# A change to a kernel

A Trainium2 kernel in Tile. Each change is traced through the code before it is run; then its result is given, and at the end why.

## The inputs

From the reference program:

~~~python
D_MODEL = 1024
BATCH = 1
SEQ = 512
DEPTH = 1
DEC_BATCH = 1
DEC_SEQ = 2048
PAST_LEN = 128
POOL_WINDOWS = (2, 4, 8, 16)
POOL_GROUPS = len(POOL_WINDOWS)
POOL_WIDTH = D_MODEL // 2
POOL_GROUP_DIM = POOL_WIDTH // POOL_GROUPS
N_HEADS = 8
QK_NOPE_DIM = 64
QK_ROPE_DIM = 32
QK_HEAD_DIM = QK_NOPE_DIM + QK_ROPE_DIM
V_HEAD_DIM = 64
Q_LORA_RANK = 256
KV_LORA_RANK = 128
ATTN_WIDTH = N_HEADS * V_HEAD_DIM
MIX_WIDTH = POOL_WIDTH + ATTN_WIDTH
IN_PROJ_WIDTH = POOL_WIDTH + Q_LORA_RANK + KV_LORA_RANK + QK_ROPE_DIM
Q_BLOCK = 128
ROPE_THETA = 10000.0
D_FF = 2816
CONV_WIDTH = 3
EPS = 1e-6
kernel_name = 'hymba_pool_mla_convffn_encoder'
_drawn_inputs = setup_inputs
def setup_inputs(seed: int = 0) -> dict:
    key = jax.random.key(seed)
    ks = jax.random.split(key, 20)
    f32 = jnp.float32
    def normal(k, shape, scale):
        return jax.random.normal(k, shape, f32) * scale
    def gain(k, shape):
        return 1.0 + 0.02 * jax.random.normal(k, shape, f32)
    return {
        'x_prompt': normal(ks[0], (BATCH, SEQ, D_MODEL), 1.0),
        'x_sample': normal(ks[1], (DEC_BATCH, DEC_SEQ, D_MODEL), 1.0),
        'norm_mix_g': gain(ks[2], (DEPTH, D_MODEL)),
        'w_in': normal(ks[3], (DEPTH, D_MODEL, IN_PROJ_WIDTH), D_MODEL ** -0.5),
        'q_norm_g': gain(ks[4], (DEPTH, Q_LORA_RANK)),
        'w_uq': normal(ks[5], (DEPTH, Q_LORA_RANK, N_HEADS * QK_HEAD_DIM), Q_LORA_RANK ** -0.5),
        'kv_norm_g': gain(ks[6], (DEPTH, KV_LORA_RANK)),
        'w_ukv': normal(ks[7], (DEPTH, KV_LORA_RANK, N_HEADS * (QK_NOPE_DIM + V_HEAD_DIM)), KV_LORA_RANK ** -0.5),
        'w_pool': normal(ks[8], (DEPTH, POOL_GROUPS, POOL_GROUP_DIM, POOL_GROUP_DIM), POOL_GROUP_DIM ** -0.5),
        'pool_scale': gain(ks[9], (DEPTH, POOL_WIDTH)),
        'w_out': normal(ks[10], (DEPTH, MIX_WIDTH, D_MODEL), MIX_WIDTH ** -0.5),
        'norm_ffn_g': gain(ks[11], (DEPTH, D_MODEL)),
        'w_up': normal(ks[12], (DEPTH, D_MODEL, 2 * D_FF), D_MODEL ** -0.5),
        'conv_w': normal(ks[13], (DEPTH, CONV_WIDTH, 2 * D_FF), CONV_WIDTH ** -0.5),
        'conv_b': normal(ks[14], (DEPTH, 2 * D_FF), 0.02),
        'w_down': normal(ks[15], (DEPTH, D_FF, D_MODEL), D_FF ** -0.5),
        'final_norm_g': gain(ks[16], (D_MODEL,)),
    }
def setup_inputs(seed=0):
    import zlib
    import numpy as np
    out = dict(_drawn_inputs(seed))
    spreads = {}
    factors = {'norm_mix_g': 4.712,
     'q_norm_g': 8.0,
     'kv_norm_g': 8.0,
     'pool_scale': 4.962,
     'norm_ffn_g': 13.149,
     'conv_b': 13.503,
     'final_norm_g': 8.164}
    for name, (base, spread) in spreads.items():
        noise = np.random.default_rng([zlib.crc32(name.encode()), seed]).standard_normal(out[name].shape)
        drawn = base * np.exp(spread * noise) if base else spread * noise
        out[name] = jnp.asarray(drawn.astype(out[name].dtype))
    for name, factor in factors.items():
        out[name] = (out[name] * factor).astype(out[name].dtype)
    return out
~~~

## The kernel

This version passes the check below. Parts that the changes do not touch are left out, as marked.

~~~python
import math
from contextlib import ExitStack
import numpy as np
import concourse.bass as bass
import concourse.tile as tile
from concourse import bass_isa, mybir
from concourse.masks import make_identity
from concourse._compat import with_exitstack
F16 = mybir.dt.float16
F32 = mybir.dt.float32
F32R = mybir.dt.float32r
I32 = mybir.dt.int32
AF = mybir.ActivationFunctionType
ALU = mybir.AluOpType
AX = mybir.AxisListType
PSUM = bass.MemoryType.PSUM
DRAM = bass.MemoryType.DRAM
P = 128
D = 1024
KT = D // P
POOL_W = 512
# ... lines 22 to 35 left out
LN_SHIFT = math.log(2.0 ** 14)
SCORE_SCALE = 1.0 / math.sqrt(QKD)
VW = 130
# ... lines 39 to 41 left out
def encoder(ctx, tc, ins, outs, seq_names=("x_prompt", "x_sample")):
# ... lines 43 to 46 left out
    for name, out in zip(seq_names, outs):
        s = ins[name].shape[1]
        seqs.append(dict(x=ins[name][0], y=out[0], S=s, base=base, name=name))
        base += s
    NTOK = base
    DFF = ins["w_down"].shape[1]
    NF = DFF // P
    cpool = ctx.enter_context(tc.tile_pool(name="const", bufs=1))
    dram = ctx.enter_context(tc.tile_pool(name="dram", bufs=1, space=DRAM))
    def tp(name, bufs, side="left", **kw):
        return tc.tile_pool(name=name, bufs=bufs, side=side, reuse_waits="tile", **kw)
    def small(shape, name, dt=F32, p=cpool, **kw):
        return p.tile(shape, dt, name=name, **kw)
    ident = small([P, P], "ident")
# ... lines 61 to 69 stand in the diff
        n_scale[0] += 1
        i = n_scale[0]
        if p is cpool:
            tags = [f"p2c{i}", f"p2s{i}", f"p2i{i}"]
        else:
            tags = ["p2c", f"p2s{n}", f"p2i{n}"]
        c = p.tile([P, n], F32, name=f"p2c{i}", tag=tags[0], bufs=bufs)
        s = p.tile([P, n], F32, name=f"p2s{i}", tag=tags[1], bufs=bufs)
        inv = p.tile([P, n], F32, name=f"p2i{i}", tag=tags[2], bufs=bufs)
        dve.tensor_scalar(out=c, in0=m, scalar1=1e-30, scalar2=1e30, op0=ALU.max, op1=ALU.min)
        dve.tensor_scalar(out=c.bitcast(I32), in0=c.bitcast(I32), scalar1=0x7F800000, scalar2=None,
                          op0=ALU.bitwise_and)
        dve.tensor_scalar(out=inv, in0=c, scalar1=pow2(1 - k), scalar2=None, op0=ALU.mult)
        dve.reciprocal(s, inv)
# ... lines 84 to 91 left out
    def recip(name, a, k=1.0, p=cpool):
        o = p.tile(list(a.shape), F32, name=name)
        if k != 1.0:
            dve.tensor_scalar(out=o, in0=a, scalar1=1.0 / k, scalar2=None, op0=ALU.mult)
            dve.reciprocal(o, o)
        else:
            dve.reciprocal(o, a)
        return o
    def split(hi, lo, src, scale=1.0):
        splits((hi, lo, src, scale))
    def splits(*parts):
        for hi, _, src, scale in parts:
            if isinstance(scale, float):
                act.activation(hi, src, AF.Copy, scale=scale)
            else:
                act.activation(hi, src, AF.Identity, scale=scale)
        for hi, lo, src, scale in parts:
            if isinstance(scale, float) and scale == 1.0:
                dve.tensor_tensor(out=lo, in0=src, in1=hi, op=ALU.subtract)
            else:
                dve.scalar_tensor_tensor(out=lo, in0=src, scalar=scale, in1=hi, op0=ALU.mult, op1=ALU.subtract)
    def scale_in_place(src, scale):
        dve.tensor_scalar(out=src, in0=src, scalar1=scale, scalar2=None, op0=ALU.mult)
    def split_by_pool(hi, lo, src, scale):
        if scale is not None:
            scale_in_place(src, scale)
        act.activation(hi, src, AF.Copy)
        pool.tensor_tensor(out=lo, in0=src, in1=hi, op=ALU.subtract)
    def rsqrt_steps(p, t, name):
        n = t.shape[-1]
        r = p.tile([P, n], F32, name=f"r_{name}", tag=f"rs_r{n}")
        pool.tensor_tensor(out=r, in0=t, in1=neg_half[:, :n], op=ALU.pow)
        yield r
# ... lines 125 to 128 left out
        yield r
# ... lines 130 to 154 left out
    def load_head(s, h):
        S = s["S"]
        i = 0 if s is seqs[0] else 1
# ... lines 158 to 167 left out
    gT = small([P, 23], "gT")
    ctab = small([P, 4, 2 * NF], "ctab")
    chunks = []
    for s in seqs:
        n = s["S"] // CT
        for c in range(n):
            chunks.append(dict(s=s, c=c, a0=c * CT, last=c == n - 1, id=f"{s['name'][2]}{c}"))
    NC = len(chunks)
    with tp("wA", 1) as wA, tp("pA", 2) as pA, tc.manual_schedule():
# ... lines 177 to 182 left out
        gs = small([P, 19], "gs")
        edge = wA.tile([P, 4, 2 * HALO], F32, name="edge")
        def load_x(k):
# ... lines 186 to 189 left out
            ch["xt"] = pA.tile([P, NT, D], F32, name=f"x_{ch['id']}", tag="xt")
# ... lines 191 to 198 left out
        def norm_sq(p, src, name, xn, steps=None):
            ssq = p.tile([P, NT], F32, name=f"ssq_{name}", tag="ssq")
            for t in range(NT):
                if steps:
                    next(steps)
                if xn is src:
# ... lines 205 to 207 left out
                act.activation(junk, src[:, t, :], AF.Square, accum_out=ssq[:, t:t + 1])
# ... lines 209 to 212 left out
        def norm_steps(p, src, name, xn, ssq, by_act=False):
            dve.tensor_scalar(out=ssq, in0=ssq, scalar1=1.0 / D, scalar2=EPS, op0=ALU.mult, op1=ALU.add)
            steps = rsqrt_steps(p, ssq, name)
            yield next(steps)
            r = next(steps)
            if by_act:
                dve.tensor_scalar(out=r, in0=r, scalar1=1024.0, scalar2=None, op0=ALU.mult)
                for t in range(NT):
                    act.activation(xn[:, t, :], src[:, t, :], AF.Identity, scale=r[:, t:t + 1])
# ... lines 222 to 227 left out
        def norm_T(ps, xn, hT, name, kp, g0):
            tpt = ps.tile([P, 2, CT], F32, name=f"tp_{name}{kp}", tag="mm" if ps is psM else "tp")
            for j in range(2):
                k = 2 * kp + j
                for t in range(NT):
                    pe.transpose(tpt[:, j, t * P:(t + 1) * P], xn[:, t, k * P:(k + 1) * P], ident)
# ... lines 234 to 240 left out
        raw = rawS_cm.enter_context(tp("rawS", 1, "right"))
# ... lines 242 to 245 left out
        w_uq_r = raw.tile([P, 2, H * QKD], F32, name="w_uq_r")
        w_ukv_r = raw.tile([P, H, 2, 64], F32, name="w_ukv_r")
        w_pl_r = raw.tile([P, 4, P], F32, name="w_pl_r")
        grow = raw.tile([23, P], F32, name="grow")
        crow = raw.tile([2 * NF, 4, P], F32, name="crow")
        am = raw.tile([P, 16], F32, name="am")
        amp = raw.tile([P, 8], F32, name="amp")
        amr = small([P, 16], "amr")
# ... lines 254 to 275 left out
        def amax(col, src, axis=AX.X, dst=None):
            d = am if dst is None else dst
            dve.tensor_reduce(d[:, col:col + 1], src, axis=axis, op=ALU.max, apply_absolute_value=True)
        def all_max(a, b):
            pool.partition_all_reduce(amr[:, a:b], am[:, a:b], channels=P, reduce_op=bass_isa.ReduceOp.max)
        gps = psL.tile([P, LATW], F32, name="gps", tag="lat")
        pe.transpose(gps[:, :23], grow, ident[:23, :23])
# ... lines 283 to 289 left out
        def w_lat_max(k):
            amax(k, w_lat_r[:, 2 * k:2 * k + 2, :], AX.XY, dst=amp)
# ... lines 292 to 316 left out
        def splits_lat():
            for kp in range(4):
# ... lines 319 to 321 left out
                if kp in (2, 3):
                    yield
# ... lines 324 to 329 left out
        amax(4, w_up_r[:, 0:2, :], AX.XY, dst=amp)
        for _ in rows:
            pass
        amax(5, w_up_r[:, 2:4, :], AX.XY, dst=amp)
        rawL_cm.close()
        def lat(k, ts, hook=None):
# ... lines 336 to 341 left out
            for t in ts:
# ... lines 343 to 346 left out
                ch["lps"].append(lp)
# ... lines 348 to 354 left out
            for t in ts:
                lp = ch["lps"][t]
                for j, (c0, c1) in enumerate(((0, QL), (QL, QL + KVL))):
                    junk = pA.tile([P, D], F32, name=f"junkl_{ch['id']}{t}{j}", tag="junk", bufs=1)
                    act.activation(junk[:, c0:c1], lp[:, c0:c1], AF.Square,
# ... lines 360 to 362 left out
        def lat_norm(k):
# ... lines 364 to 370 left out
            for t in range(NT):
                lp = ch["lps"][t]
                act.activation(latn[:, t, 0:QL], lp[:, 0:QL], AF.Identity, scale=r2[:, 2 * t:2 * t + 1])
                act.activation(latn[:, t, QL:QL + KVL], lp[:, QL:QL + KVL], AF.Identity,
                               scale=r2[:, 2 * t + 1:2 * t + 2])
# ... lines 376 to 384 left out
            pool.tensor_tensor(out=krr[:, :, 0:16], in0=krr[:, :, 0:16], in1=kt_[:, :, 0:16], op=ALU.subtract)
            pool.tensor_tensor(out=krr[:, :, 16:32], in0=krr[:, :, 16:32], in1=kt_[:, :, 16:32], op=ALU.add)
            ch["krr"] = krr
        def split_up(a, b):
            for k in range(a, b):
                hi, lo = (w_in_s[:, k, i, 0:POOL_W] for i in range(2))
                if k % 2:
                    split_by_pool(hi, lo, w_up_r[:, k, :], None)
                else:
                    split(hi, lo, w_up_r[:, k, :], swu[:, 0:1])
# ... lines 395 to 398 left out
        for k in range(2, 4):
            amax(4 + k, w_up_r[:, 2 * k:2 * k + 2, :], AX.XY, dst=amp)
# ... lines 401 to 408 left out
        for k in range(4):
            pe.transpose(cps[:, k, :], crow[:, k, :], ident[:2 * NF, :2 * NF])
# ... lines 411 to 415 left out
        uzc = small([P, NT, 2], "uzc")
        uzo = small([P, NT, 2], "uzo")
# ... lines 418 to 427 left out
        def upool(k, m):
# ... lines 429 to 442 left out
            if j == 1:
                act.activation(u[:, 2 * mp:2 * mp + 2, HALO:HALO + CT], ups, AF.Copy, scale=pow2(-21))
        def lat_T(k, part):
            ch = chunks[k]
            id_, latn, s, a0 = ch["id"], ch["latn"], ch["s"], ch["a0"]
            if part == 0:
                ch["lT"] = pA2.tile([P, 3, 2, CT], F16, name=f"lT_{id_}", tag="lT", bufs=2)
            lT = ch["lT"]
            t_ = psA.tile([P, 2, CT], F32, name=f"tl_{id_}{part}", tag="tp")
            if part == 0:
                for j in range(2):
                    for t in range(NT):
                        pe.transpose(t_[:, j, t * P:(t + 1) * P], latn[:, t, j * P:(j + 1) * P], ident)
# ... lines 456 to 458 left out
            for t in range(NT):
                pe.transpose(t_[:, 0, t * P:(t + 1) * P], latn[:, t, QL:QL + KVL], ident)
                pe.transpose(t_[:RD, 1, t * P:(t + 1) * P], ch["krr"][:, t, :], ident)
# ... lines 462 to 464 left out
        def keys_values(k, part):
            ch = chunks[k]
            id_, lT, s, a0 = ch["id"], ch["lT"], ch["s"], ch["a0"]
            if part == 0:
# ... lines 469 to 485 left out
        def queries(k):
# ... lines 487 to 503 left out
            dve.tensor_tensor(out=qa, in0=qps, in1=ch["rc"][:, 0:1, :].to_broadcast([P, 2, CT]), op=ALU.mult)
# ... lines 505 to 514 left out
        def pool_sums(k, u, eng):
            ch = chunks[k]
            c, last, id_ = ch["c"], ch["last"], ch["id"]
            W = CT + 2 * HALO
            bufs_ = [pA2.tile([P, 4, W], F32, name=f"s{id_}_{j}", tag=f"s{j}", bufs=1) for j in range(2)]
            cur, lo, hi = u, 0, W
            for lev in range(4):
                nxt = bufs_[lev % 2]
                if lev == 0:
                    lo += 1
                    x, y = cur[:, lev:, lo - 1:hi - 1], cur[:, lev:, lo:hi]
                else:
                    d = 2 ** (lev - 1)
                    lo, hi = lo + d, hi - d
                    x, y = cur[:, lev:, lo - d:hi - d], cur[:, lev:, lo + d:hi + d]
                eng.tensor_tensor(out=nxt[:, lev:, lo:hi], in0=x, in1=y, op=ALU.add)
                cur = nxt
                yield
            mid = slice(HALO, HALO + CT)
            es = []
            for cond, a, e in ((c == 0, 0, 0), (last, CT - HALO, HALO)):
                if cond:
                    for j in range(2):
# ... lines 538 to 540 left out
                        es.append((j, a, tmp))
            for g, w in enumerate(WINDOWS):
                sm = bufs_[g % 2][:, g, mid]
                dve.scalar_tensor_tensor(out=sm, in0=sm, scalar=1.0 / w, in1=u[:, g, mid],
                                         op0=ALU.mult, op1=ALU.subtract)
                yield
            for j, a, tmp in es:
                dve.tensor_tensor(out=bufs_[j][:, j::2, HALO + a:2 * HALO + a], in0=tmp,
                                  in1=u[:, j::2, HALO + a:2 * HALO + a], op=ALU.subtract)
            pls = pA2.tile([P, 2, 4, CT], F16, name=f"pls_{id_}", tag="pls", bufs=1)
            ch["pls"] = pls
            for j in range(2):
                split(pls[:, 0, j::2, :], pls[:, 1, j::2, :], bufs_[j][:, j::2, mid])
                yield
# ... lines 555 to 566 left out
        def halo(k):
# ... lines 568 to 571 left out
            else:
# ... lines 573 to 575 left out
                to_sum.append(k - 1)
            if ch["last"]:
                dve.memset(u[:, :, CT + HALO:CT + 2 * HALO], 0.0)
                to_sum.append(k)
        to_sum, to_mix = [], []
        cur_sum = [None]
        def sums(n=99):
            for _ in range(n):
                if cur_sum[0] is None:
# ... lines 585 to 589 left out
                if next(g, 1) == 1:
                    cur_sum[0] = None
                    to_mix.append(x)
# ... lines 593 to 599 left out
        amax(6, w_ukv_r[:, :, 0, :], AX.XY)
        amax(7, w_ukv_r[:, :, 1, :], AX.XY)
        amax(8, uq_v[:, :, :, 0:ND], AX.XYZ)
        amax(9, uq_v[:, :, :, ND:QKD], AX.XYZ)
        amax(10, w_pl_r, AX.XY)
# ... lines 605 to 611 left out
        qm = small([P, 1], "qm")
# ... lines 613 to 623 left out
        def split_uq(k):
            src = uq_v[:, k]
            hi, lo = (w_uq_s[:, k, i, :] for i in range(2))
            split(v(hi, 0, 512, ND), v(lo, 0, 512, ND), src[:, :, 0:ND], swq[:, 0:1])
            splits(*((v(hi, c, c + P, HR), v(lo, c, c + P, HR), src[:, :, r:r + HR], swqb[:, 0:1])
# ... lines 629 to 665 left out
        cs = recip("cs", qk_f, SCORE_SCALE)
        iswp = recip("iswp", swp)
        rho = small([P, 4], "rho")
# ... lines 669 to 717 left out
        lat_T(k, 1)
        keys_values(k - 1, 1)
        sums(4)
        sums()
        keys_values(k, 0)
        keys_values(k, 1)
        queries(k)
        mix()
        psA_cm.close()
    wC = out_ctx.enter_context(tp("wC", 1))
    w_o = wC.tile([P, 9, D], F32, name="w_o")
    iswo = wC.tile([P, 1], F32, name="iswo")
# ... lines 730 to 736 stand in the diff
            nc.sync.dma_start(w_o[:, m + 1, :], wo[:, m, :])
            yield
        for m in range(8):
            f = rho[:, m:m + 1] if m < 4 else ikv[:, 0:1]
            dve.tensor_copy(f2[:, m:m + 1], f)
            yield
            for hf in range(2):
                dve.tensor_reduce(am2[:, 2 * m + hf:2 * m + hf + 1], w_o[:, m + 1, hf * 512:hf * 512 + 512], axis=AX.X,
                                  op=ALU.max, apply_absolute_value=True)
                yield
            am_ = am2[:, 2 * m:2 * m + 2]
# ... lines 748 to 756 stand in the diff
        yield
        for m in range(2):
            yield from split_w_out(m, 4)
    def split_w_out(m, n=2):
        w = D // n
        for j in range(n):
            c = slice(j * w, j * w + w)
            split(w_o_part(m, 0)[:, c], w_o_part(m, 1)[:, c], w_o[:, m + 1, c], f2[:, m:m + 1])
            yield
    pCa = out_ctx.enter_context(tp("pCa", 2))
    psS_cm = ExitStack()
    psS = psS_cm.enter_context(tp("psS", 6, space=PSUM))
# ... lines 769 to 777 left out
    def c_oT(k, mp, n=2, ps=None):
# ... lines 779 to 785 left out
        if ps is None:
            ps = psY.tile([P, 2, CT], F32, name=f"tpo_{id_}{mp}", tag="tp")
        m0 = mp * n
        for j in range(n):
            for t in range(NT):
                pe.transpose(ps[:, j, t * P:(t + 1) * P], ch["ot"][:, t, (m0 + j) * P:(m0 + j + 1) * P], ident)
        split(mat[:, 0, m0:m0 + n, :], mat[:, 1, m0:m0 + n, :], ps)
    def c_mm(ch, t, nn, m, ps):
        for i, (a, b) in enumerate(THREE):
            pe.matmul(ps, ch["mpt" if m < 4 else "mat"][:, a, m % 4, t * P:(t + 1) * P],
                      w_o_part(m, b)[:, nn * 512:(nn + 1) * 512],
                      start=m == 0 and i == 0, stop=m == 7 and i == 2)
    with tp("pB", 2) as pB, tp("psX", 1, "right", space=PSUM) as psX, \
         tp("psT", 1, "right", space=PSUM) as psT, tc.manual_schedule():
        kq[1] = pB
        ones_f = pB.tile([P, 256], F32, name="ones_f", tag="mr2")
        dve.memset(ones_f, 1.0)
        ones2 = pB.tile([P, P], F32R, name="ones2", bufs=1)
# ... lines 804 to 809 stand in the diff
            nkt = S // P
            nq = min(2, nkt) if nkt <= 4 else 1
            w = nq * P
            assert nkt * w <= 2048
            n = 512 // w
            banks = [(t, min(t + n, nkt)) for t in range(0, nkt, n)]
            ne = min(3, len(banks))
            for h in range(H):
                for q0 in range(0, S, w):
                    units.append(dict(s=s, h=h, q0=q0, nq=nq, w=w, nkt=nkt, banks=banks, early=range(ne),
                                      late=range(ne, len(banks)), first=q0 == 0, st={}))
        heads = [(s, h) for s in seqs for h in range(H)]
        state = {}
        nbank = [0]
        def bank(name):
            nbank[0] += 1
            return (psS if nbank[0] % 7 else psT).tile([P, 512], F32, name=name, tag="st")
        def st_scores(i, b):
            u = units[i]
            s, h, w = u["s"], u["h"], u["w"]
            if u["first"] and b == 0:
                j = [x for x in range(len(heads)) if heads[x][0] is s and heads[x][1] == h][0]
# ... lines 832 to 834 left out
            st = u["st"][b] = bank(f"st_{i}_{b}")
            t0, t1 = u["banks"][b]
            for t in range(t0, t1):
                for n, (x, y) in enumerate(THREE):
                    pe.matmul(st[:, (t - t0) * w:(t - t0 + 1) * w], kt[:, x, t * P:(t + 1) * P],
                              qt[:, y, u["q0"]:u["q0"] + w], start=n == 0 and t == t0, stop=n == 2,
                              skip_group_check=True)
        def st_max(i, b):
            u = units[i]
            w = u["w"]
            t0, t1 = u["banks"][b]
            st = u["st"][b]
            if t1 - t0 == 4:
                if b == 0:
                    u["mx3"] = pB.tile([P, P, 3], F32, name=f"mx3_{i}", tag="mx3")
                if b == 3:
                    u["mx2"] = pB.tile([P, P], F32, name=f"mx2_{i}", tag="mx2")
                dve.tensor_reduce(u["mx2"] if b == 3 else u["mx3"][:, :, b], st.rearrange("p (t q) -> p q t", q=w),
                                  axis=AX.X, op=ALU.max)
            elif b:
                for t in range(2):
                    dve.tensor_tensor(out=u["mx"][:, :w], in0=st[:, t * w:(t + 1) * w], in1=u["mx"][:, :w], op=ALU.max)
            else:
                u["mx"] = pB.tile([P, 256], F32, name=f"mx_{i}", tag="mx")
                dve.tensor_reduce(u["mx"][:, :w], st[:, :(t1 - t0) * w].rearrange("p (t q) -> p q t", q=w), axis=AX.X,
                                  op=ALU.max)
        def st_fold(i):
            u = units[i]
# ... lines 863 to 883 stand in the diff
            nq = u["nq"]
            mc = pB.tile([P, 2], F32, name=f"mc_{i}", tag="mc")
            m = mc[:, 0:nq]
            dve.tensor_reduce(m, u["xp"].rearrange("p (j k) -> p j k", j=nq), axis=AX.X, op=ALU.max)
            hi, lo = p3[:, 0:nq, :, 0], p3[:, 0:nq, :, 1]
            mb = m.rearrange("p (j o) -> p j o", o=1).to_broadcast([P, nq, 4])
# ... lines 890 to 905 stand in the diff
            w = u["w"]
            t0, t1 = u["banks"][b]
            n = t1 - t0
            r = slice(32 * b, 32 * b + 2)
            pe.matmul(u["st"][b][:, :n * w].rearrange("p (t q) -> p t q", q=w), ones2[r, :],
                      u["mr"][r, :w].rearrange("p (o q) -> p o q", o=1).to_broadcast([2, n, w]), start=False,
                      stop=True, skip_group_check=True, tile_position=(32 * b, 0))
        def cols(u, b):
            t0, t1 = u["banks"][b]
            return slice(t0 * u["w"], t1 * u["w"])
        def st_exp(i, b):
            u = units[i]
# ... lines 918 to 934 stand in the diff
        def st_lo(i, b):
            u = units[i]
            c = cols(u, b)
            pool.tensor_tensor(out=u["pl"][:, c], in0=u["pf"][:, c], in1=u["ph"][:, c], op=ALU.subtract)
        def st_pv(i, part):
# ... lines 940 to 946 stand in the diff
            jobs = [(j, t) for j in range(nq) for t in range(nkt)]
            n = len(jobs)
            parts = PARTS
            for j, t in jobs[parts[part] * n // 16:parts[part + 1] * n // 16]:
                c0 = t * w + j * P
                pe.matmul(op[:, j, 0:129], u["ph"][:, c0:c0 + P], V[:, k0 + t, h, 0:129], start=t == 0, stop=False)
                pe.matmul(op[:, j, 64:129], u["pl"][:, c0:c0 + P], V[:, k0 + t, h, 64:129], start=False,
                          stop=t == nkt - 1)
        def st_out(i):
            u = units[i]
            s, h, nq, op = u["s"], u["h"], u["nq"], u["op"]
            qi = u["q0"] // P
            grp = qi // 4
            key = ("t", s["base"], h, grp)
            if key not in state:
                state[key] = pB.tile([P, 4, VW], F32, name=f"t_{i}", tag="tacc")
            tt = state[key]
            act.activation(tt[:, qi % 4:qi % 4 + nq, 0:129], op[:, 0:nq, 0:129], AF.Copy)
            if (qi + nq) % 4 == 0 or (qi + nq) * P == s["S"]:
                n = qi % 4 + nq
                pool.tensor_tensor(out=tt[:, :n, 64:128], in0=tt[:, :n, 64:128], in1=tt[:, :n, 0:64], op=ALU.add)
        def st_out2(i):
            u = units[i]
            s, h, nq = u["s"], u["h"], u["nq"]
            qi = u["q0"] // P
            grp = qi // 4
            tt = state["t", s["base"], h, grp]
            if (qi + nq) % 4 == 0 or (qi + nq) * P == s["S"]:
                n = qi % 4 + nq
                ri = pB.tile([P, 4], F32, name=f"ri_{i}", tag="ri")
                dve.reciprocal(ri[:, :n], tt[:, :n, 128])
                okey = ("o", s["base"], h // 2, grp)
                if h % 2 == 0:
                    state[okey] = pB.tile([P, 4, P], F32, name=f"o_{i}", tag="opair", bufs=5)
                ot = state[okey]
                b0 = (h % 2) * 64
                dve.tensor_tensor(out=ot[:, :n, b0:b0 + 64], in0=tt[:, :n, 64:128],
                                   in1=ri[:, :n].rearrange("p (n o) -> p n o", o=1).to_broadcast([P, n, 64]), op=ALU.mult)
                if h % 2 == 1:
                    r0 = grp * 512
# ... lines 987 to 995 stand in the diff
                if (t, nn) not in ps_first:
                    ps_first[t, nn] = psS.tile([P, 512], F32, name=f"ps_C0{t}{nn}", tag="st")
                c_mm(chunks[0], t, nn, m, ps_first[t, nn])
        def run(fn, k, *a):
            if 0 <= k < NU:
                fn(k, *a)
        def some(fn, k, bs):
            if 0 <= k < NU:
                for b in bs:
                    if b < len(units[k]["banks"]):
                        fn(k, b)
# ... lines 1007 to 1029 stand in the diff
            l3=lambda i: some(st_lo, i, [3]),
# ... lines 1031 to 1043 stand in the diff
            for x in order.split():
                step[x](i)
            if i >= NU // 4 and i % 4 in (0, 1):
                next(prep, None)
            if i == NU - 8:
                for _ in prep:
                    pass
# ... lines 1051 to 1072 stand in the diff
    ups, downs = [x[0] for x in blocks], [x[1] for x in blocks]
    CMAX = 512
    BMAX = max(sum(n for _, _, n in b) for b in downs)
    NCH = max(len(b) for b in ups + downs)
    NTM = CMAX // P
    PIECES = [(p0, min(8, NF - p0)) for p0 in range(0, NF, 8)]
    w_up = ins["w_up"][0].rearrange("(k p) f -> p k f", p=P)
    w_dn = ins["w_down"][0].rearrange("(f p) d -> p f d", p=P)
    ffn_ctx = ExitStack()
    pW = ffn_ctx.enter_context(tp("pW", 3, "right"))
    pE = ffn_ctx.enter_context(tp("pE", 2, "right"))
    pH = ffn_ctx.enter_context(tp("pH", NCH, "right"))
# ... lines 1085 to 1096 left out
    def load_h2(bi, ci):
# ... lines 1098 to 1107 left out
        h2.append((t.rearrange("p (k r) t -> p k r t", r=2)[:, :, :, a - a0:hi - a0], hi - a, a == 0, last))
# ... lines 1109 to 1113 left out
    def load_up(bi, f):
        raws = []
        for side in range(2):
            col = f + side * NF
            wr = pW.tile([P, KT, P], F32, name=f"wr_{bi}_{f}_{side}", tag="wr")
            nc.sync.dma_start(wr, w_up[:, :, col * P:(col + 1) * P])
            raws.append(wr)
# ... lines 1121 to 1123 left out
    def prep_up(bi, f, raws, ws):
        if bi == 0:
            am = pE.tile([P, 2], F32, name=f"wam_{f}", tag="wam")
            for side, wr in enumerate(raws):
                dve.tensor_reduce(am[:, side:side + 1], wr, axis=AX.XY, op=ALU.max, apply_absolute_value=True)
            ar = pE.tile([P, 2], F32, name=f"war_{f}", tag="war")
            pool.partition_all_reduce(ar, am, channels=P, reduce_op=bass_isa.ReduceOp.max)
            yield
            sc, inv = pow2_scale(ar, 15, p=pE)
            dve.tensor_copy(sF2[:, :, f], sc)
            for side in range(2):
                c = cw2[:, :, side, f:f + 1]
                dve.tensor_scalar(out=c, in0=c, scalar1=inv[:, side:side + 1], scalar2=None, op0=ALU.mult)
        for side, wr in enumerate(raws):
            col = f + side * NF
            w = pW.tile([P, KT, 2, P], F16, name=f"ws_{bi}_{f}_{side}", tag="ws", bufs=4)
            split(w[:, :, 0, :], w[:, :, 1, :], wr, sF[:, col:col + 1])
            ws.append(w)
            yield
    def up_chunk(bi, f, ci, ws, h2, gm, hook=None):
# ... lines 1144 to 1146 left out
        for side in range(2):
            col = f + side * NF
            ps = psU_[0].tile([P, 512], F32, name=f"up_{bi}_{f}_{ci}_{side}", tag="u")
            m = 0
            for k in range(KT):
                if hook and (side, k) == (0, 2):
                    hook()
                for x, y in THREE:
                    pe.matmul(ps[:, :ncol], ws[side][:, k, x, :], ht[:, k, y, :ncol],
                              start=m == 0, stop=m == 3 * KT - 1)
                    m += 1
            c = pE.tile([P, CMAX], F32, name=f"c_{bi}_{f}_{ci}_{side}", tag=f"c{side}",
                        bufs=2 if side == 0 else NCH + 1)
            act.activation(c[:, :n], ps[:, :n], AF.Identity, scale=cw[:, 1, col:col + 1], bias=ctab[:, 3, col:col + 1])
# ... lines 1161 to 1171 left out
            cc.append(c)
# ... lines 1173 to 1175 left out
        dve.tensor_reduce(gm[:, ci:ci + 1], gf[:, :n], axis=AX.X, op=ALU.max, apply_absolute_value=True)
        return gf
    def up_scale(bi, f, gm):
        gmx = pE.tile([P, 1], F32, name=f"gmx_{bi}_{f}", tag="gmx")
        dve.tensor_reduce(gmx, gm[:, :len(ups[bi])], axis=AX.X, op=ALU.max)
# ... lines 1181 to 1191 left out
    def g_scale(bi, nm, f0, f1, rr):
        imx = pE.tile([P, 1], F32, name=f"imx{nm}_{bi}", tag="imx")
        dve.tensor_reduce(imx, invG[:, f0:f1], axis=AX.X, op=ALU.max)
        imr = pE.tile([P, 1], F32, name=f"imr{nm}_{bi}", tag=f"imr{nm}")
        pool.partition_all_reduce(imr, imx, channels=P, reduce_op=bass_isa.ReduceOp.max)
        sM = pE.tile([P, 1], F32, name=f"sM{nm}_{bi}", tag="sM")
        dve.reciprocal(sM, imr)
        dve.tensor_scalar(out=rr[:, f0:f1], in0=invG[:, f0:f1], scalar1=sM[:, 0:1], scalar2=None, op0=ALU.mult)
        return imr
    def load_down(bi, d):
        raws = []
        for pi, (p0, pn) in enumerate(PIECES):
            wr = pW.tile([P, 8, P], F32, name=f"wd_{bi}_{d}_{pi}", tag="wr")
            nc.sync.dma_start(wr[:, :pn, :], w_dn[:, p0:p0 + pn, d * P:(d + 1) * P])
            raws.append(wr)
        return raws
    def max_down(d, raws):
        am = pE.tile([P, 4], F32, name=f"dam_{d}", tag="dam")
        for pi, (p0, pn) in enumerate(PIECES):
            dve.tensor_reduce(am[:, pi:pi + 1], raws[pi][:, :pn, :], axis=AX.XY, op=ALU.max, apply_absolute_value=True)
        am1 = pE.tile([P, 1], F32, name=f"dam1_{d}", tag="dam1")
        dve.tensor_reduce(am1, am[:, :len(PIECES)], axis=AX.X, op=ALU.max)
        ar = pE.tile([P, 1], F32, name=f"dar_{d}", tag="dar")
        pool.partition_all_reduce(ar, am1, channels=P, reduce_op=bass_isa.ReduceOp.max)
# ... lines 1216 to 1220 left out
    def split_down(bi, d, raws, rr, f0, f1, out):
        if f0 >= f1:
            return
        fs = pE.tile([P, NF], F32, name=f"fs_{bi}_{d}_{f0}", tag="fs")
        dve.tensor_scalar(out=fs[:, f0:f1], in0=rr[:, f0:f1], scalar1=sD[:, d:d + 1], scalar2=None, op0=ALU.mult)
        for f in range(f0, f1):
            pi, fi = divmod(f, 8)
            if fi == 0:
                out.append(pW.tile([P, 8, 2, P], F16, name=f"wds_{bi}_{d}_{pi}", tag="ws", bufs=4))
            w = out[pi]
            split(w[:, fi, 0, :], w[:, fi, 1, :], raws[pi][:, fi, :], fs[:, f:f + 1])
    def down_mm(bi, d, ci, w, f0, f1, acc, hooks=()):
        s, a, n = downs[bi][ci]
        o = sum(x[2] for x in downs[bi][:ci])
        for f in range(f0, f1):
            part = int(f == NF - 1)
            if f in (0, NF - 1):
                acc[part] = psU_[0].tile([P, 512], F32, name=f"dn{part}_{bi}_{d}_{ci}", tag="u")
            if f in hooks:
                run_post()
            for x, y in THREE:
                pe.matmul(acc[part][:, :n], w[f // 8][:, f % 8, x, :], G_[0][:, f, y, o:o + n],
                          start=f in (0, NF - 1) and (x, y) == (0, 0), stop=f >= NF - 2 and (x, y) == (1, 0))
    def down_sum(bi, d, ci, acc, ysc):
        n = downs[bi][ci][2]
        yt = pE.tile([P, CMAX], F32, name=f"yt_{bi}_{d}_{ci}", tag="c0")
        act.activation(yt[:, :n], acc[0][:, :n], AF.Identity, scale=ysc[0][:, 0:1])
# ... lines 1248 to 1250 left out
    def down_post(bi, d, ci, yt, ys, ssq):
        nt = downs[bi][ci][2] // P
        yp = psY.tile([P, 4, P], F32, name=f"yp_{bi}_{d}_{ci}", tag="tp")
        for t in range(nt):
            pe.transpose(yp[:, t, :], yt[:, t * P:(t + 1) * P], ident)
        dst = ys[ci][:, :nt, d * P:(d + 1) * P]
        dve.tensor_tensor(out=dst, in0=yp[:, :nt, :], in1=dst, op=ALU.add)
        for t in range(nt):
            act.activation(yp[:, t, :], ys[ci][:, t, d * P:(d + 1) * P], AF.Square, accum_out=ssq[ci][:, t, d:d + 1])
# ... lines 1260 to 1263 left out
    def gained(y, d, eng):
        g = fng[:, d * P:(d + 1) * P].rearrange("p (o c) -> p o c", o=1).to_broadcast([P, y.shape[1], P])
        eng.tensor_tensor(out=y, in0=y, in1=g, op=ALU.mult)
# ... lines 1267 to 1273 left out
    def final_norm(bi, ci, ys, ssq):
# ... lines 1275 to 1278 left out
        dve.tensor_reduce(sq[:, :nt], ssq[ci][:, :nt, :], axis=AX.X, op=ALU.add)
# ... lines 1280 to 1282 left out
        parts = 2 if end else 1
        w = D // parts
        for t in range(nt):
            for j in range(parts):
                c = slice(j * w, j * w + w)
                y = ys[ci][:, t, c]
                if t % 2:
                    act.activation(y, y, AF.Identity, scale=r[:, t:t + 1])
# ... lines 1291 to 1294 left out
    with tp("pC", 2) as pC, tc.manual_schedule():
        dve.tensor_scalar(out=i2, in0=sg2, scalar1=1024.0, scalar2=None, op0=ALU.mult)
        dve.reciprocal(i2, i2)
# ... lines 1298 to 1307 left out
        def c_add(ch, t, ps):
            xt = ch["xt"]
            for nn in range(2):
                c = slice(nn * 512, (nn + 1) * 512)
                dve.scalar_tensor_tensor(out=xt[:, t, c], in0=ps[t, nn], scalar=iswo[:, 0:1], in1=xt[:, t, c],
                                         op0=ALU.mult, op1=ALU.add)
        def c_norm(k):
# ... lines 1315 to 1324 left out
            for t in range(NT):
# ... lines 1326 to 1328 left out
                act.activation(rows[:, t, :, 0, :], x, AF.Copy)
                pool.tensor_tensor(out=rows[:, t, :, 1, :], in0=x, in1=rows[:, t, :, 0, :], op=ALU.subtract)
                nc.sync.dma_start(s["h2"][a0 + t * P:a0 + (t + 1) * P, :], rows[:, t].rearrange("p k r c -> p (k r c)"))
        gB = pC.tile([P, D], F32, name="gB", bufs=1)
        nc.scalar.dma_start(gB, ins["norm_ffn_g"].to_broadcast([P, D]))
        c_load(0)
        c_load(1)
        for k in range(NC):
# ... lines 1337 to 1347 left out
            else:
                pss = {(t, nn): psS.tile([P, 512], F32, name=f"ps_C{k}{t}{nn}", tag="st")
# ... lines 1350 to 1352 left out
                for t in range(NT):
                    for nn in range(2):
                        for m in range(8):
                            if m % 4 == 0:
# ... lines 1357 to 1359 left out
                                if k == NC - 2 and sl == 2:
                                    prep = prep_up(0, 0, raws, nxt)
                                if k == NC - 2 and sl % 2 == 0:
                                    next(prep, None)
# ... lines 1364 to 1379 left out
    with tp("pG", 1) as pG, tc.manual_schedule():
        G_[0] = pG.tile([P, NF, 2, BMAX], F16, name="G")
        fng = pG.tile([P, D], F32, name="fng")
        nc.scalar.dma_start(fng, ins["final_norm_g"].rearrange("(o d) -> o d", o=1).to_broadcast([P, D]))
# ... lines 1384 to 1386 left out
        for bi, (up, dn) in enumerate(blocks):
            nb = len(up)
            rr = pE.tile([P, NF], F32, name=f"rr_{bi}", tag="rr")
            for f in range(NF):
# ... lines 1391 to 1399 left out
                prep = iter(()) if last else prep_up(bi, f + 1, raws, nxt)
                if gfs:
                    next(prep, None)
                for ci in range(len(gfs), nb):
                    gfs.append(up_chunk(bi, f, ci, ws, h2, gm, run_post))
                    if bi and f == 0 and ci == 0:
                        raws = load_up(bi, 1)
                        prep = prep_up(bi, 1, raws, nxt)
                        continue
                    if not last:
                        run_all(prep)
                        continue
                    if ci == 0:
                        imA = g_scale(bi, "A", 0, NF - 1, rr)
# ... lines 1414 to 1421 left out
                run_all(prep)
# ... lines 1423 to 1426 left out
            imB = g_scale(bi, "B", NF - 1, NF, rr)
# ... lines 1428 to 1433 left out
            for ci, (s, a, n) in enumerate(dn):
                t = pH.tile([P, NTM, D], F32, name=f"y_{bi}_{ci}", tag="hy")
                nc.sync.dma_start(t[:, :n // P, :], s["x1"][a:a + n, :].rearrange("(t p) d -> p t d", p=P))
                ys.append(t)
                ssq.append(pE.tile([P, NTM, KT], F32, name=f"ssq_{bi}_{ci}", tag=f"fssq{ci}", bufs=1))
            h2.clear()
            for d in range(KT):
                w, dws = dws, []
                ysc = []
                for nm, im in (("A", imA), ("B", imB)):
                    y_ = pE.tile([P, 1], F32, name=f"ysc{nm}_{bi}_{d}", tag=f"ysc{nm}")
                    dve.tensor_tensor(out=y_, in0=isD[:, d:d + 1], in1=im, op=ALU.mult)
                    ysc.append(y_)
# ... lines 1447 to 1449 left out
                elif bi + 1 < len(blocks):
                    raws = load_up(bi + 1, 0)
                    nxt = []
                    prep = prep_up(bi + 1, 0, raws, nxt)
                accs = [{} for _ in dn]
                for ci in range(nb):
                    if d == 0 and ci == 0 and nb > 1:
                        cuts = sorted({0, min(16, NF - 1), NF - 1, NF})
                        for f0, f1 in zip(cuts, cuts[1:]):
                            for cj in range(2):
                                if (f1, cj) != (NF, 1):
                                    down_mm(bi, d, cj, w, f0, f1, accs[cj])
# ... lines 1462 to 1471 left out
                    if not more and bi + 1 < len(blocks) and ci == min(1, nb - 1):
                        next(prep, None)
# ... lines 1474 to 1479 left out
                    if mids:
                        post.append((bi, d, ci, down_sum(bi, d, ci, accs[ci], ysc), ys, ssq))
                    if more and bi == 0 and ci == 0 and d > 0:
                        ar = max_down(d + 1, raws)
                    if not mids:
                        if more:
                            split_down(bi, d + 1, raws, rr, 8, min(16, NF), dws)
                        elif bi + 1 < len(blocks):
                            run_all(prep)
                        post.append((bi, d, ci, down_sum(bi, d, ci, accs[ci], ysc), ys, ssq))
# ... lines 1490 to 1493 left out
def ffn_blocks(seqs):
# ... lines 1495 to 1497 left out
    for runs in ([(b, 0, h), (a, 0, a["S"])], [(b, h, b["S"] - h)]):
        up, down = [], []
        for s, t, n in runs:
            end = t + n
            x = t
            while x < end:
                m = end - x if end - x <= 511 or (end == s["S"] and end - x == 512) else 511
                up.append((s, x, m))
                x += m
            down += [(s, x, min(512, end - x)) for x in range(t, end, 512)]
        blocks.append((up, down))
    return blocks
def shape_constants(S):
# ... lines 1511 to 1514 left out
    row = np.concatenate([cos, sin], axis=1).reshape(S // P, P, RD).transpose(1, 0, 2)
    col = np.stack([np.tile(cos.T, (H, 1)), np.tile(sin.T, (H, 1))], axis=1) * np.float32(2.0 ** -20)
# ... lines 1517 to 1541 left out
~~~

## The check

Each version is built for the chip and then run in the instruction-level simulator with its race detector on. The run must end, and the outputs must be finite and agree with the reference within bounds. A version can fail by a data race, a semaphore race, a deadlock, NaN or inf, wrong values, a read of memory that it has not written, or a refusal by the build. The simulator fills memory that was never written with NaN and refuses most reads of bytes that still belong to an earlier tile. Tile gives a tile its slot at its first write; tiles of one tag take their slots in the order in which the code first writes them, while other ready work may be reordered; a deadlock over slots is found when the kernel is built.

## Change 1, to the kernel above

~~~diff
--- before.py
+++ after.py
@@ -61,9 +61,7 @@
     make_identity(nc, ident)
     neg_half = small([P, 16], "neg_half")
     dve.memset(neg_half, -0.5)
-    ln_shift = small([P, 1], "ln_shift")
-    dve.memset(ln_shift, LN_SHIFT)
-    act.activation(small([P, 1], "warm"), ln_shift, AF.Square)
+    act.activation(small([P, 1], "warm"), neg_half[:, 0:1], AF.Square)
     n_scale = [0]
     def pow2_scale(m, k, p=cpool, bufs=None):
         n = m.shape[-1]
@@ -730,7 +728,7 @@
     f2 = wC.tile([P, 8], F32, name="f2")
     def w_o_part(m, part):
         return w_o[:, m, part * 512:part * 512 + 512].bitcast(F16)
-    def prep_w_out(raw):
+    def prep_w_out(raw, bank):
         am2 = raw.tile([P, 17], F32, name="am2", bufs=1)
         wo = ins["w_out"][0].rearrange("(k p) n -> p k n", p=P)
         for m in range(8):
@@ -748,9 +746,16 @@
             dve.tensor_scalar(out=am_, in0=am_, scalar1=f2[:, m:m + 1], scalar2=None, op0=ALU.mult)
         dve.tensor_reduce(am2[:, 16:17], am2[:, 0:16], axis=AX.X, op=ALU.max, apply_absolute_value=True)
         yield
+        pm = bank("pm")
+        pe.transpose(pm[0:1, 0:P], am2[:, 16:17], ident)
+        yield
+        m1 = raw.tile([1, 1], F32, name="m1", bufs=1)
+        dve.tensor_reduce(m1, pm[0:1, 0:P], axis=AX.X, op=ALU.max)
+        yield
+        pe.transpose(pm[:, 0:1], m1.to_broadcast([1, P]), ident[:1, :1])
+        yield
         amr2 = raw.tile([P, 1], F32, name="amr2", bufs=1)
-        pool.partition_all_reduce(amr2, am2[:, 16:17], channels=P, reduce_op=bass_isa.ReduceOp.max)
-        yield
+        dve.tensor_copy(amr2, pm[:, 0:1])
         swo, swo_i = pow2_scale(amr2, 15)
         dve.tensor_copy(iswo, swo_i)
         dve.tensor_scalar(out=f2, in0=f2, scalar1=swo[:, 0:1], scalar2=None, op0=ALU.mult)
@@ -804,6 +809,9 @@
         dve.tensor_copy(ones2, ones_f[:, 0:P])
         p3 = pB.tile([P, 2, 4, 32], F32, name="p3", bufs=1)
         dve.memset(p3, 0.0)
+        shift = pB.tile([P, 1], F32, name="shift", bufs=1)
+        dve.reciprocal(shift, cs)
+        dve.tensor_scalar(out=shift, in0=shift, scalar1=LN_SHIFT, scalar2=None, op0=ALU.mult)
         units = []
         for s in seqs:
             S = s["S"]
@@ -863,21 +871,15 @@
             if len(u["banks"]) == 4:
                 u["mx"] = pB.tile([P, 256], F32, name=f"mx_{i}", tag="mx")
                 dve.tensor_reduce(u["mx"][:, 0:P], u["mx3"], axis=AX.X, op=ALU.max)
-        def side_tile(i):
-            if ("x", i) not in state:
-                state["x", i] = psX.tile([P, 512], F32, name=f"x_{i}", tag="x")
-            return state["x", i]
         def st_T(i):
             u = units[i]
+            x = state["x", i] = psX.tile([P, 512], F32, name=f"x_{i}", tag="x")
             parts = [u["mx"][:, j * P:(j + 1) * P] for j in range(u["nq"])]
             if u["nq"] == 1:
-                if i > LAG and units[i - 1 - LAG]["nq"] > 1:
-                    dve.tensor_tensor(out=parts[0], in0=parts[0], in1=u["mx2"], op=ALU.max)
-                else:
-                    parts.append(u["mx2"])
-            xp = u["xp"] = side_tile(i - 1)[:, 512 - len(parts) * P:]
+                parts.append(u["mx2"])
+            u["xp"], u["mrp"] = x[:, 0:256], x[:, 256:256 + u["w"]]
             for j, part in enumerate(parts):
-                pe.matmul(xp[:, j * P:(j + 1) * P], part, ident, is_transpose=True, start=True, stop=True,
+                pe.matmul(u["xp"][:, j * P:(j + 1) * P], part, ident, is_transpose=True, start=j == 0, stop=True,
                           skip_group_check=True)
         def st_redT(i):
             u = units[i]
@@ -890,16 +892,16 @@
             dve.tensor_scalar(out=hi.bitcast(I32), in0=mb.bitcast(I32), scalar1=-4096, scalar2=None,
                               op0=ALU.bitwise_and)
             for j in range(nq):
-                dve.tensor_scalar(out=lo[:, j], in0=mb[:, j], scalar1=p3[:, j, 0, 0:1], scalar2=None,
-                                  op0=ALU.subtract)
+                dve.tensor_scalar(out=lo[:, j], in0=mb[:, j], scalar1=p3[:, j, 0, 0:1], scalar2=shift[:, 0:1],
+                                  op0=ALU.subtract, op1=ALU.subtract)
         def st_rep(i):
             u = units[i]
             nq, w = u["nq"], u["w"]
             for j in range(nq):
-                pe.matmul(u["xp"][:, j * P:(j + 1) * P], p3[:, j].rearrange("p a b -> p (a b)"), ident,
-                          is_transpose=True, start=True, stop=True, skip_group_check=True)
+                pe.matmul(u["mrp"][:, j * P:(j + 1) * P], p3[:, j].rearrange("p a b -> p (a b)"), ident,
+                          is_transpose=True, start=False, stop=True, skip_group_check=True)
             mr = pB.tile([P, 256], F32R, name=f"mr2_{i}", tag="mr2")
-            act.activation(mr[:, :w], u["xp"][:, :w], AF.Copy, scale=-1.0)
+            act.activation(mr[:, :w], u["mrp"][:, :w], AF.Copy, scale=-1.0)
             u["mr"] = mr
         def st_r1(i, b):
             u = units[i]
@@ -918,17 +920,16 @@
             if b == 0:
                 u["pf"] = pB.tile([P, 2048], F32, name=f"pf_{i}", tag="pf")
             c = cols(u, b)
-            act.activation(u["pf"][:, c], u["st"][b][:, :c.stop - c.start], AF.Exp, bias=ln_shift[:, 0:1],
-                           scale=cs[:, 0:1])
-        def st_hi(i, b):
+            act.activation(u["pf"][:, c], u["st"][b][:, :c.stop - c.start], AF.Exp, scale=cs[:, 0:1])
+        def st_hi(i, b, n=1, eng=None):
             u = units[i]
             if "ph" not in u:
                 u["ph"] = pB.tile([P, 2048], F16, name=f"ph_{i}", tag="ph", bufs=3)
                 u["pl"] = pB.tile([P, 2048], F16, name=f"pl_{i}", tag="pl", bufs=3)
-            c = cols(u, b)
-            if len(u["banks"]) == 4:
-                c = slice(c.start, cols(u, b + 1).stop)
-            if b:
+            if b >= len(u["banks"]):
+                return
+            c = slice(cols(u, b).start, cols(u, b + n - 1).stop)
+            if eng is dve:
                 dve.tensor_copy(u["ph"][:, c], u["pf"][:, c])
             else:
                 act.activation(u["ph"][:, c], u["pf"][:, c], AF.Copy)
@@ -940,7 +941,7 @@
             u = units[i]
             s, h, nq, nkt, w = u["s"], u["h"], u["nq"], u["nkt"], u["w"]
             if part == 0:
-                op = side_tile(i + LAG) if units[min(i + LAG + 1, NU - 1)]["nq"] == 1 else bank(f"op_{i}")
+                op = state["x", i + 2] if nq == 1 and i + 2 < NU else bank(f"op_{i}")
                 u["op"] = op[:, :2 * 129].rearrange("p (j c) -> p j c", j=2)
             op = u["op"]
             k0 = s["base"] // P
@@ -987,9 +988,8 @@
                     nc.sync.dma_start(s["ma"][r0:r0 + n * P, (h // 2) * P:(h // 2 + 1) * P]
                                       .rearrange("(t p) c -> p t c", p=P), ot[:, :n, :])
         NU = len(units)
-        prep = prep_w_out(pB)
-        LAG = 2
-        PARTS = [0, 10, 16]
+        prep = prep_w_out(pB, bank)
+        PARTS = [0, 8, 16]
         ps_first = {}
         def c_mm2(t, m):
             for nn in range(2):
@@ -1007,23 +1007,26 @@
         step = dict(
             r=lambda i: some(st_r1, i, range(4)),
             e=lambda i: some(st_exp, i, range(4)),
-            A=lambda i: run(st_pv, i - LAG, 0),
-            P=lambda i: run(st_pv, i - LAG, 1),
+            e0=lambda i: some(st_exp, i, range(3)),
+            e1=lambda i: some(st_exp, i, [3]),
+            A=lambda i: run(st_pv, i - 1, 0),
+            B=lambda i: run(st_pv, i - 2, 1),
             L=lambda i: some(st_scores, i + 1, [3]),
             a=lambda i: some(st_scores, i + 2, [0]),
             b=lambda i: some(st_scores, i + 2, [1]),
             c=lambda i: some(st_scores, i + 2, [2]),
             t=lambda i: some(st_scores, i + 3, [0]),
             u=lambda i: some(st_scores, i + 3, [1]),
-            v=lambda i: some(st_max, i + 3, [0]),
-            w=lambda i: some(st_max, i + 3, [1]),
             M=lambda i: some(st_max, i + 1, [3]),
             x=lambda i: some(st_max, i + 2, [0]),
             y=lambda i: some(st_max, i + 2, [1]),
             z=lambda i: some(st_max, i + 2, [2]),
             F=lambda i: run(st_fold, i + 2),
-            h=lambda i: run(st_hi, i, 0),
-            f=lambda i: run(st_hi, i, len(units[i]["banks"]) // 2) if i >= 0 else None,
+            h0=lambda i: run(st_hi, i, 0),
+            h1=lambda i: run(st_hi, i, 1),
+            f1=lambda i: run(st_hi, i, 1, 1, dve),
+            f2=lambda i: run(st_hi, i, 2, 1, dve),
+            f3=lambda i: run(st_hi, i, 3, 1, dve),
             l0=lambda i: some(st_lo, i, [0]),
             l1=lambda i: some(st_lo, i, [1]),
             l2=lambda i: some(st_lo, i, [2]),
@@ -1031,13 +1034,13 @@
             T=lambda i: run(st_T, i + 1),
             d=lambda i: run(st_redT, i + 1),
             R=lambda i: run(st_rep, i + 1),
-            o=lambda i: run(st_out, i - LAG),
-            q=lambda i: run(st_out2, i - LAG - 1))
-        START = ["a b x y", "a b T d t x u y R", "r e T d t R x y u f l1 h l0",
-                 "r e T d t R x y u f l1 h l0", "r e T d A P R x y f l1 h l0 o q"]
-        ORDER2 = "r e A P o T d a b x R f l1 y h q l0 c z F"
-        TURN = "r e A L a P M x T d o b h f R y l0 l1 c z F q"
-        ORDER = "r e A L a P M x T d o b h R y l0 l1 c z F f l2 l3 q"
+            o=lambda i: run(st_out, i - 2),
+            q=lambda i: run(st_out2, i - 3))
+        START = ["a b x y", "a b T d t x u y R", "r e T d t R x y u f1 l1 h0 l0",
+                 "r e T d t R x y u f1 l1 h0 l0 A", "r e T d B o R x y f1 l1 h0 l0 A"]
+        ORDER2 = "r e B o T d a b x R f1 l1 y h0 A q l0 c z F"
+        TURN = "r e B o L a M x T d b h0 f1 R y l0 l1 A c z F q"
+        ORDER = "r e0 B L o e1 a M f2 T d b c h0 R h1 l2 l0 l1 A x y z F f3 l3 q"
         for i in range(-2, NU):
             now, then = (units[min(max(k, 0), NU - 1)]["nq"] for k in (i, i + 1))
             order = START[i + 2] if i + 2 < len(START) else ORDER if now == 1 else TURN if then == 1 else ORDER2
@@ -1051,22 +1054,21 @@
                 c_load_m(0)
                 c_load_m(1)
         todo = [(0, 0), (0, 1), (1, 0), (1, 1), (0, 2), (1, 2), (0, 3), (1, 3)]
-        for i in range(NU, NU + LAG):
-            for part in range(2):
-                run(st_pv, i - LAG, part)
-            run(st_out2, i - LAG - 1)
-            run(st_out, i - LAG)
-            m = i - NU
+        st_pv(NU - 2, 1)
+        st_pv(NU - 1, 0)
+        st_out(NU - 2)
+        st_pv(NU - 1, 1)
+        st_out(NU - 1)
+        for m in range(2):
             if m == 1:
                 for mp in range(2):
                     c_oT(0, mp, 2, psS.tile([P, 512], F32, name=f"tpo_C0{mp}", tag="st")
                          .rearrange("p (m t) -> p m t", m=2))
-            if m == LAG - 1:
                 st_out2(NU - 1)
             for x in range(3 * m + 2, 3 * m + 5):
                 list(split_w_out(x))
-            for t, m in todo[:4]:
-                c_mm2(t, m)
+            for t, k in todo[:4]:
+                c_mm2(t, k)
             del todo[:4]
     mix_ctx.close()
     blocks = ffn_blocks(seqs)
~~~

### Trace

1. Hunks in order.
- `ln_shift` goes; the warm-up Square reads `neg_half[:, 0:1]`.
- `prep_w_out(raw, bank)`: the cross-partition max leaves `partition_all_reduce` for two PE transposes through a PSUM tile `pm` from `bank`, plus SBUF `m1` [1,1].
- `shift` [P,1] in pB, from `cs`.
- `st_T` allocates `x_{i}` in psX (tag "x", one slot); `xp` is columns 0:256, `mrp` 256:256+w; start flags change.
- `st_redT` subtracts `shift` from `lo`; `st_rep` writes `mrp` with start=False.
- `st_exp` loses its bias; `st_hi` takes an engine and handles one bank per call.
- `st_pv` puts `op` in `x_{i+2}` or in a bank.
- PARTS, the steps and the orders change; the lag becomes 1 for part 0 and 2 for part 1.
- The tail is unrolled; the inner loop variable `m` becomes `k` and no longer collides with the outer `m`.

2. Geometry. S=512 gives nkt=4, nq=2, w=256, two banks, 16 units (0..15). S=2048 gives nkt=16, nq=1, w=128, four banks, 128 units (16..143). NU=144.

3. Shift algebra. Previously exp(cs·(s−m)+LN_SHIFT). Now `shift` = LN_SHIFT/cs, lo = m−hi−shift, and `mr` is the negative, so the accumulated score is s−m+shift; times cs this is the same exponent. Does coarser F32R rounding of the larger `lo` hurt? Any rounding is one value per query, shared by all keys, and the row sum in column 128 is built from the same exponentials, so `ri` cancels it. The peak stays near 2^14, inside fp16. `shift` is per query partition while `cs` scales by key partition; this needs `cs` uniform, and its making is partly left out. Both pointer scalars are F32, so they share a dtype, as the Trainium skill's VectorE page requires of two in one instruction.

4. PSUM flags in `x`. `st_T` j=0 uses start=True, which by the PSUM page clears the bits of the entire bank on the written quadrants. j=1 at 128:256 without start finds clear bits and overwrites. `mrp` (256:384, or two blocks to 512) also lies in columns not written since, so it overwrites. Could `op` intervene between T and R and leave bits set? In ORDER the sequence is `T d b c h0 R h1 l2 l0 l1 A`: A follows R. For nq=2, `op` is in a bank. So the flags hold on every unit.

5. `op` in `x_{i+2}`. Loop 17: T makes x_18, d reads xp, R writes mrp and ACT reads it, A writes columns 0:129 for unit 16 (`state["x", 18]` exists). Only j=0 is used, so columns 129:258 stay untouched. Loop 18: B finishes unit 16, o reads it, then T asks for x_19. One slot suffices: every x_18 access precedes T in code. Loop 142: unit 141 uses x_143, made in that loop. Loop 143: unit 142 has i+2=144, so it takes a bank, and no new score banks are requested there. The tail's unit 143 likewise.

6. Halves. START at i=1: A is part 0 of unit 0; i=2: `B o` then A of unit 1. ORDER2 at i=3: B of unit 1. No gap. Tail: A reached 142 and B 141; the printed lines run 142 part 1, 143 part 0, out 142, 143 part 1, out 143. `st_out2` is missing for 141 and 142, yet it acts only when (qi+1)%4==0; their qi are 13 and 14, and 143 has 15, called at m=1.

7. `st_hi`. ORDER does f2 (bank 2) after e0, h0, h1, then f3 after e1; each l follows its own producer. For two-bank units h0 and f1 cover both. `ph`, `pl` are allocated on whichever call comes first. All 16 key tiles are written before A of the next loop.

8. `pm` operands. `pe.transpose(pm[0:1, 0:P], am2[:, 16:17], ident)` gives [1,128]; the reduce gives `m1`; transposing `m1` broadcast to [1,128] with `ident[:1,:1]` gives [128,1]. `am2` columns 0:16 are written by then. The second transpose overwrites column 0 after the reduce has read it. Shapes close.

9. Bank slots: psS 6 + psT 1. In ORDER the end of a loop leaves unit i+1 with four banks and i+2 with three: 7 live. Does anything ask for an eighth?
- Loop 15 (TURN): A takes `op_14`; unit 16 holds 4, unit 17 holds 2; then c needs an eighth.
- Loop 16: 17 holds 4, 18 holds 3; A takes `op_15` (nq=2, so a bank): an eighth.
- `pm`: the printed yields make 8+24+1 calls first, so `pm` is call 34. Calls fall on i=36, 37, 40, 41..., so call 34 is i=101, with units 102 (4) and 103 (3) live. Count: 32+16+348+3=399, so `pm` is number 400, 400%7=1, in psS. Its last read is call 37 at i=108.

So code order alone oversubscribes three times.

10. Is that a cycle? The check states that first writes of one tag keep code order while other ready work may be reordered. Take `pm`: it needs `exp(102, 0)`, which needs `st_r1(102, 0)`, which needs `mr` of 102, made in loop 101 from x_102, and a `pf` slot last used by unit 100. None of these waits on `pm` or on a later "st" tile. Once written, `pm`'s reduce, second transpose and copy depend only on each other and on ready data, so it is released without bank 401 or later. `op_15` needs `r`/`e0` of 17, hence T(17) with L(17,3), which was first written before it; no loop. c(17,2) needs `r`/`e0` of 16, whose `mr` came in loop 15. No data cycle in any of the three. If `tc.manual_schedule()` fixed PE to strict code order, each would block, since the releasing `st_r1` stands behind the blocked write; its meaning is not printed, so this stays a risk.

11. The psT member: numbers 399 and 406 are seven apart; 399 is unit 103 bank 2, released by e0 of loop 103 and not held by `pm`.

12. Tail. After the last units, `ps_first` takes four psS tiles and `tpo` two: six, once ops and scores are released. `t, k` unpacking no longer overwrites `m`.

13. Weighing. Values, flags and reads all close. The riskiest new access is `op` in `x_{i+2}`, closed by A standing after R in ORDER and o before the next T. The residual danger is a slot deadlock at build from eight live banks; without a dependency cycle and with ready work allowed to move, a pass is forecast, with deadlock as the main alternative.

Verdict before the run: it passes the check (chance of passing: 64 in 100).

### Result

The version deadlocked.

~~~text
DeadlockException: Deadlock detected!
Tile st_17_2_5387 (needed by I-5388, InstMatmult from kernel.py::847) is waiting for a slot of tag 'st' of pool 'psS' (bufs=6); all of that tag's slots are held by op_14_5378, st_16_0_5235, st_16_1_5248, st_16_3_5318, st_17_0_5331, st_17_1_5355.
If the tiles on a line above must be live at the same time, raise bufs= for their tag or give some of them another tag.
  line 1541, in kernel: nc = build(arrays)
  line 1534, in build: with tile.TileContext(nc) as tc:
~~~

## Trying a fix

Step 9 found it: in loop 15, `c` requests `st_17_2` while `op_14`, unit 16's four banks and `st_17_0`, `st_17_1` live; the unlisted `st_16_2`, number 49, holds psT. The code order step 10 called a risk binds. `op_15` and `pm`, also in step 9, need other room.

~~~diff
--- before.py
+++ after.py
@@ -749,10 +749,7 @@
         pm = bank("pm")
         pe.transpose(pm[0:1, 0:P], am2[:, 16:17], ident)
-        yield
         m1 = raw.tile([1, 1], F32, name="m1", bufs=1)
         dve.tensor_reduce(m1, pm[0:1, 0:P], axis=AX.X, op=ALU.max)
-        yield
         pe.transpose(pm[:, 0:1], m1.to_broadcast([1, P]), ident[:1, :1])
-        yield
         amr2 = raw.tile([P, 1], F32, name="amr2", bufs=1)
         dve.tensor_copy(amr2, pm[:, 0:1])
@@ -942,5 +939,5 @@
             s, h, nq, nkt, w = u["s"], u["h"], u["nq"], u["nkt"], u["w"]
             if part == 0:
-                op = state["x", i + 2] if nq == 1 and i + 2 < NU else bank(f"op_{i}")
+                op = state["x", i + 2] if i + 2 < NU and units[i + 2]["nq"] == 1 else bank(f"op_{i}")
                 u["op"] = op[:, :2 * 129].rearrange("p (j c) -> p j c", j=2)
             op = u["op"]
@@ -989,5 +986,5 @@
                                       .rearrange("(t p) c -> p t c", p=P), ot[:, :n, :])
         NU = len(units)
-        prep = prep_w_out(pB, bank)
+        prep = prep_w_out(pB, lambda name: psX.tile([P, 512], F32, name=name, tag="x"))
         PARTS = [0, 8, 16]
         ps_first = {}
@@ -1047,6 +1044,6 @@
             for x in order.split():
                 step[x](i)
-            if i >= NU // 4 and i % 4 in (0, 1):
-                next(prep, None)
+                if x == "o" and i >= NU // 4 and i % 4 in (0, 1):
+                    next(prep, None)
             if i == NU - 8:
                 for _ in prep:
~~~

Units 14 and 15 accumulate in x_16 and x_17, after R and finished before the next T. Then st_17_2 is number 53: six live banks in psS and st_16_2 in psT, exactly full. Later loops peak at seven. The pm chain runs unbroken between o and T, when the single psX slot is free. Risks are the columns 256 and 257 shared with mrp, safe by order, and the so far unexercised broadcast transpose of m1. Chance of passing: 83 in 100.

The patched version passed the check.

The run confirms the three placements together: outputs 14 and 15 in `x_16` and `x_17`, and `pm` in psX between `o` and `T`. It tests none of them alone, and the patched version was not run on a chip. The patch cures the fault for the check. It gives up three yields inside the `pm` chain and the place of `prep` after a whole loop. The printed lines show no further place to mend.

## Why change 1 failed

Under `tc.manual_schedule()` a blocked slot request also blocks what follows on its engine. The matmuls `r` and `B`, after which `e0`, `e1` and `o` can free slots, stand in loop 16 behind the matmul of `c` on PE; the result bears this out. Before the change, `pm` did not exist.

On a chip. The build stops while the instructions are being ordered, so no program exists and nothing reaches a chip.

The trace in hindsight. Step 9 made the right count ("then c needs an eighth"). Step 10 discarded it: "No data cycle in any of the three." It assumed that `r` of loop 16 could pass the blocked `c` matmul, though both are on PE. The step named `tc.manual_schedule()` as a risk and still leaned on reordering. Its release argument for `pm`, "Once written", starts after the very write that cannot get a slot, and step 13 inherits this.

Step 9's "oversubscribes three times" is also short. By its own dates `pm` lives from i=101 to i=108, so in code order `c` of loop 102 would again need an eighth slot.

The old code showed the protection: `side_tile(i + LAG) if units[min(i + LAG + 1, NU - 1)]["nq"] == 1` kept `op_13`, `op_14` and `op_15` out of "st".

Recounted, the other two requests that step 9 lists hold as well. In loop 16 `op_15` is number 59, with units 17 and 18 filling psS; at i=101 `pm` is number 400, with `st_103_2` in psT. Both would block likewise under PE code order, though no run stopped at them. The patched version asks "st" for neither.

To carry over. When a change adds a tile to a shared tag inside a `tc.manual_schedule()` block, count the live slots at every request while that tile lives, transition loops included. Where a request must wait, check whether the instructions that release a slot, or those they wait for, stand behind the blocked write on its engine, even without a data cycle. Here `e0` and `o` would free the slots, and they wait for `r` and `B` on PE.
